# A change to a kernel

A Trainium2 kernel in Tile. Each change is traced through the code before it is run; then its result is given, and at the end why.

## The inputs

From the reference program:

~~~python
D_MODEL = 1024
BATCH = 1
SEQ = 2048
DEPTH = 1
N_META = 16
GRID_W = 64
HEAD_DIM = 64
N_Q_HEADS = 8
N_KV_HEADS = 2
GQA_GROUP = N_Q_HEADS // N_KV_HEADS
ATTN_WIDTH = N_Q_HEADS * HEAD_DIM
KV_WIDTH = N_KV_HEADS * HEAD_DIM
FOURIER_GROUPS = 8
FOURIER_GROUP_DIM = 64
FOURIER_WIDTH = FOURIER_GROUPS * FOURIER_GROUP_DIM
MIX_WIDTH = FOURIER_WIDTH + ATTN_WIDTH
IN_WIDTH = 2 * FOURIER_WIDTH + ATTN_WIDTH + 2 * KV_WIDTH + ATTN_WIDTH
SPLIT_POINTS = (FOURIER_WIDTH, 2 * FOURIER_WIDTH, 2 * FOURIER_WIDTH + ATTN_WIDTH,
                2 * FOURIER_WIDTH + ATTN_WIDTH + KV_WIDTH,
                2 * FOURIER_WIDTH + ATTN_WIDTH + 2 * KV_WIDTH)
Q_BLOCK = 128
ROPE_THETA = 10000.0
AXIS_ROT_DIM = HEAD_DIM // 2
AXIS_N_FREQ = AXIS_ROT_DIM // 2
EPS = 1e-6
CHUNK = 64
QBLK = 128
P_DIM = 256
MLA_HEADS = 8
Q_LORA = 256
KV_LORA = 128
NOPE_D = 64
ROPE_D = 32
V_D = 64
ML_HEADS = 4
ML_HD = 128
ML_W = ML_HEADS * ML_HD
CONV_K = 4
MIX_W = MLA_HEADS * V_D + ML_W
TOP_K = 2
def setup_inputs(seed=0):
    out = dict(first_inputs(seed))
    for name, value in second_inputs(seed + 1).items():
        if name != "x":
            out[name + "_2"] = value
    return out
def setup_inputs(seed=0):
    import zlib
    import numpy as np
    out = dict(_drawn_inputs(seed))
    spreads = {}
    factors = {'b_fmix': 3.063,
     'q_norm_g': 8.0,
     'k_norm_g': 8.0,
     'q_norm_g_2': 5.097,
     'kv_norm_g_2': 4.708,
     'b_igate_2': 64.0,
     'ml_skip_2': 12.637,
     'b_router_group_2': 55.755,
     'b_router_expert_2': 23.401,
     'norm_ple_g_2': 38.911,
     'conv_b_2': 6.967,
     'mh_norm_g_2': 6.497,
     'norm_ffn_g_2': 3.478}
    for name, (base, spread) in spreads.items():
        noise = np.random.default_rng([zlib.crc32(name.encode()), seed]).standard_normal(out[name].shape)
        drawn = base * np.exp(spread * noise) if base else spread * noise
        out[name] = __import__('jax').numpy.asarray(drawn.astype(out[name].dtype))
    for name, factor in factors.items():
        out[name] = (out[name] * factor).astype(out[name].dtype)
    return out
~~~

## The kernel

This version passes the check below. Parts that the changes do not touch are left out, as marked.

~~~python
import itertools
import math
from contextlib import ExitStack
import numpy as np
import concourse.bass as bass
import concourse.tile as tile
from concourse import mybir
from concourse.masks import make_identity
F32 = mybir.dt.float32
F32R = mybir.dt.float32r
BF = mybir.dt.bfloat16
I32 = mybir.dt.int32
# ... lines 13 to 15 left out
PSUM = bass.MemoryType.PSUM
# ... lines 17 to 20 left out
D = 1024
class Env:
    def __init__(self, nc, tc, dram):
        self.nc, self.tc, self.d = nc, tc, dram
        self.side = "left"
    def pool(self, name, bufs, **k):
        k.setdefault("side", self.side)
        return self.tc.tile_pool(name=name, bufs=bufs, reuse_waits="tile", **k)
    def flip(self):
        self.side = "right" if self.side == "left" else "left"
    def beside(self, gen):
        self.flip()
        next(gen)
        self.flip()
# ... lines 35 to 38 left out
    def constants(self, pool):
        nc = self.nc
        self.ident = pool.tile([128, 128], F32, name="ident")
# ... lines 42 to 48 left out
        self.cols = pool.tile([128, 3, 64], F32, name="cols")
# ... lines 50 to 52 left out
def split(e, hi, lo, src, scale=None, eng=None):
    nc = e.nc
    if scale is None:
        nc.scalar.activation(hi, src, AF.Copy)
        (eng or nc.vector).tensor_tensor(lo, src, f32(hi), op=ALU.subtract)
    else:
        nc.scalar.activation(hi, src, AF.Copy, scale=scale)
        nc.vector.scalar_tensor_tensor(lo, src, scale, f32(hi), op0=ALU.mult, op1=ALU.subtract)
# ... lines 61 to 81 left out
    return bass.AP(tensor=ap.tensor, offset=ap.offset, ap=[[0, p], [1, n]])
HEAD = 42
def phase_a(e, beside):
    nc, tc, d = e.nc, e.tc, e.d
    FIN = e.scratch("FIN", [L, 512])
    FG = e.scratch("FG", [512, S])
    AG = e.scratch("AG", [512, S])
# ... lines 89 to 93 left out
    with ExitStack() as st:
        pool = lambda n, b, **k: st.enter_context(e.pool(n, b, **k))
        cst = pool("a_cst", 1)
        wp = pool("a_w", 2)
        ld = pool("a_ld", 2)
# ... lines 99 to 101 left out
        early = st.enter_context(ExitStack())
# ... lines 103 to 106 left out
        gcol = cst.tile([128, 8], F32, name="gcol")
# ... lines 108 to 112 left out
        U = {}
# ... lines 114 to 117 left out
        def prep(t):
            n = NM if t == 16 else 128
            src = d["meta_tokens"] if t == 16 else x[t * 128:(t + 1) * 128, :]
# ... lines 121 to 127 left out
            if t == 16:
                hi, lo = mhi, mlo
            else:
# ... lines 131 to 134 left out
                hi, lo = (u[:, :, c:c + 128] for u in U[t // 4])
# ... lines 136 to 141 left out
        def qk_post(name, p, t, n, r0):
# ... lines 143 to 152 left out
            src = qn
            if t != 16:
# ... lines 155 to 166 left out
                src = t1
            pend.append((name, src, nh, n, r0))
        def qk_store():
            name, src, nh, n, r0 = pend.pop(0)
# ... lines 171 to 182 left out
        for half in range(2):
            toks = list(range(8 * half, 8 * half + 8)) + ([16] if half == 0 else [])
            for ci, (name, c0, cn) in enumerate(chunks):
                whi = wp.tile([128, 8, 512], F32R, name="whi")
                wlo = wp.tile([128, 8, 512], F32R, name="wlo")
                for k in range(8):
                    ws = ld.tile([128, 512], F32, name="ws", bufs=3)
                    nc.sync.dma_start(ws[:, :cn], w_in[k * 128:(k + 1) * 128, c0:c0 + cn])
                    split(e, whi[:, k, :cn], wlo[:, k, :cn], ws[:, :cn], gcol[:, k:k + 1])
                if name in ("fin", "kv", "q"):
                    for i, t in enumerate(toks):
                        n = NM if t == 16 else 128
                        if ci == 0:
                            ahead = toks[i + (2 if half == 0 else 4):][:1]
# ... lines 197 to 200 left out
                        if t == 16:
                            hi, lo = mhi, mlo
                        else:
                            c = (t % 4) * 128
                            hi, lo = (u[:, :, c:c + 128] for u in U[t // 4])
# ... lines 206 to 224 left out
                else:
                    dst = FG if name == "fg" else AG
                    for m in range(4):
                        for q in range(2 * half, 2 * half + 2):
# ... lines 229 to 235 left out
                            hi, lo = U[q]
# ... lines 237 to 243 left out
def rope1_table():
    rows = S // 64
# ... lines 246 to 281 left out
def fourier(e, psum, side):
    nc, d = e.nc, e.d
    FIN = e.scratch("FIN", [L, 512])
    FG = e.scratch("FG", [512, S])
    MIXT = e.scratch("MIXT", [1024, S])
    YD = e.scratch("YD", [22, 48 * 2, 512])
    with ExitStack() as st:
# ... lines 289 to 319 left out
        yield
        wk = pool("b_2", 2)
        for c in range(4):
# ... lines 323 to 325 left out
            for k2 in range(22):
# ... lines 327 to 332 left out
                yield
            frf = fr.rearrange("p r a b -> p r (a b)")
            for q in range(4):
# ... lines 336 to 343 left out
                yield
def phase_c(e, side):
    nc, tc, d = e.nc, e.tc, e.d
    AG = e.scratch("AG", [512, S])
# ... lines 348 to 355 left out
    with ExitStack() as st:
        other = "left" if side == "right" else "right"
        near = lambda n, b, **k: st.enter_context(e.pool(n, b, side=other, **k))
        far = lambda n, b, **k: st.enter_context(e.pool(n, b, side=side, **k))
        qp = [far("c_q0", 1)]
        kp = [far("c_k0", 1)]
        ld = far("c_ld", 1)
        hd = far("c_hd", 3)
        pmx = far("c_pmx", 2, space=PSUM)
        K = {}
        Q = {}
        def load_kv(g):
            kh = kp[g].tile([128, L], F32R, name="kh")
            kl = kp[g].tile([65, L], F32R, name="kl")
            for half in range(2):
                kf = ld.tile([128, L // 2], F32, name="kf")
                c = slice(half * (L // 2), (half + 1) * (L // 2))
# ... lines 373 to 377 left out
            vf = ld.tile([128, 17, 64], F32, name="vf")
# ... lines 379 to 382 left out
            for p, sl in ((128, slice(0, 16)), (NM, slice(16, 17))):
# ... lines 384 to 389 left out
        def load_q(u):
            h, b = divmod(u, NB)
            qf = ld.tile([64, QB], F32, name="qf", bufs=2)
# ... lines 393 to 402 left out
        def max_step(u, s):
# ... lines 404 to 407 left out
            if j < 4:
                nc.tensor.matmul(p, t1[:, i * 128:(i + 1) * 128], kh[:, j * 512:(j + 1) * 512], start=True, stop=True)
                nc.vector.reduce_max(mx[:, i, j:j + 1], p, axis=AX.X)
            else:
                nc.tensor.matmul(p[:, :NM], t1[:, i * 128:(i + 1) * 128], kh[:, S:L], start=True, stop=True)
                nc.vector.reduce_max(mx[:, i, j:j + 1], p[:, :NM], axis=AX.X)
        def max_done(u):
            t1, t2, ag, mx = Q[u]
            m = hd.tile([128, 8], F32, name="m")
            nc.vector.reduce_max(m, mx, axis=AX.X)
            return m
        def max_turn(u, m):
            t2 = Q[u][1]
            p = pmx.tile([128, 512], F32, name="pmx")
            nc.tensor.transpose(p[:8, :128], m, e.ident)
# ... lines 423 to 425 left out
        NU = 8 * NB
        load_kv(0)
        load_q(0)
        yield
        for s in range(40):
            max_step(0, s)
            yield
        max_turn(0, max_done(0))
        yield
        qp.append(far("c_q1", 1))
        beside = fourier(e, lambda: pmx.tile([128, 512], F32, name="pmx"), side)
        kp.append(near("c_k1", 1))
        qp.append(near("c_q2", 1))
# ... lines 439 to 445 left out
        def scores(u, i):
# ... lines 447 to 449 left out
            p = pss.tile([128, QB], F32, name="ps")
            for j in range(QB // 512):
                c = slice(j * 512, (j + 1) * 512)
# ... lines 453 to 455 left out
            nc.scalar.activation(pe[:n], p[:n], AF.Exp, scale=0.125)
# ... lines 457 to 461 left out
        def values(u, i, between):
# ... lines 463 to 467 left out
            for j in range(QB // 512):
                if j:
                    between()
                c = slice(j * 512, (j + 1) * 512)
# ... lines 472 to 474 left out
        def finish(u):
# ... lines 476 to 478 left out
            for j, acc in enumerate(A.pop(u)):
# ... lines 480 to 490 left out
        steps = [(u, i) for u in range(NU) for i in range(17)]
        todo = []
        turn = None
        def next_max(i):
            nonlocal turn
            if todo:
                max_step(*todo.pop(0))
                if not todo:
                    turn = i + 1, u + 1, max_done(u + 1)
        for n, (u, i) in enumerate(steps):
# ... lines 501 to 508 left out
            if n >= LAG:
                values(*steps[n - LAG], lambda: next_max(i))
            if turn and i == turn[0]:
                max_turn(*turn[1:])
                turn = None
            next_max(i)
            if i >= 13 or i % 4 == 3:
                next(beside, None)
                if i >= 14:
                    next(beside, None)
        for n in range(len(steps) - LAG, len(steps)):
            values(*steps[n], lambda: None)
        for _ in beside:
            pass
def load_split(*args, **kw):
    g = split_steps(*args, **kw)
    w = next(g)
# ... lines 526 to 553 stand in the diff
        pool = lambda n, b, **k: st.enter_context(e.pool(name + n, b, **k))
        if not early:
            op, wp = pool("o", 2), pool("w", 1)
        stage = pool("st", 2)
        ld = pool("ld", 2)
        mp = [pool("m0", 1)]
        if early:
            wp = pool("w", 1)
        ps = pool("ps", 2, space=PSUM)
        M = {}
        def load(t):
            mf = ld.tile([128, 8, 128], F32, name="mf")
            nc.sync.dma_start(mf, MIX.rearrange("(k p) s -> p k s", p=128)[:, :, t * 128:(t + 1) * 128])
            M[t] = mf
        def halve(t):
            mh = mp[t > 0].tile([128, 8, 128], F32R, name="mh")
            ml = mp[t > 0].tile([128, 8, 128], F32R, name="ml")
            split(e, mh, ml, M.pop(t))
            return mh, ml
        W = []
        for j in range(2):
            W.append(load_split(e, wp, stage, w, 1024, 512, f"w{j}", c0=j * 512))
            if j == 0:
                load(0)
                first = halve(0)
        load(1)
        if early:
            yield
# ... lines 582 to 584 left out
        mp.append(pool("m1", 2))
        xp = pool("x", 2)
# ... lines 587 to 591 left out
        for t in range(16):
            r = slice(t * 128, (t + 1) * 128)
            if t and t + 1 < 16:
                load(t + 1)
            mh, ml = halve(t) if t else first
            xt = xp.tile([128, D], F32, name="xt")
            nc.sync.dma_start(xt, res[r, :])
            p = ps.tile([128, D], F32, name="p")
            for j, (wh, wl) in enumerate(W):
# ... lines 601 to 606 left out
def phase_d(e):
# ... lines 608 to 621 left out
    yield from project_out(e, MIXT, d["w_out"][0], d["x"][0], d["final_g"], "d_", post, False)
def phase_e(e, then):
# ... lines 624 to 633 left out
    with ExitStack() as st:
        pool = lambda n, b, **k: st.enter_context(e.pool(n, b, **k))
        cst = pool("e_cst", 1)
        ld = pool("e_ld", 3)
# ... lines 638 to 641 left out
        wp = pool("e_w", 1)
        pt = pool("e_pt", 2, space=PSUM)
        pm = pool("e_pm", 3, space=PSUM)
        gcol = cst.tile([128, 8], F32, name="gcol")
        nc.sync.dma_start(gcol, d["norm_mix_g_2"][0].rearrange("(k p) -> p k", p=128))
# ... lines 647 to 652 left out
        for k in range(8):
            ws = ld.tile([128, 512], F32, name="ws")
            rows = w_in[k * 128:(k + 1) * 128]
            nc.sync.dma_start(ws[:, :416], rows[:, :416])
            nc.sync.dma_start(ws[:, 416:NT], rows[:, 1440:1448])
            split(e, th[:, k], tl[:, k], ws[:, :NT], gcol[:, k:k + 1])
        fh, fl = load_split(e, wp, ld, w_in, 1024, 1024, "f", gcol, 416)
        U = {}
        GB = 256
# ... lines 662 to 668 left out
        def prep(g):
            hi = ut.tile([128, 8, GB], F32R, name="uhi")
            lo = ut.tile([128, 8, GB], F32R, name="ulo")
            for i in range(GB // 128):
                t = g * (GB // 128) + i
                xt = ld.tile([128, D], F32, name="xt", bufs=2)
# ... lines 675 to 680 left out
                c = slice(i * 128, (i + 1) * 128)
                for j in range(2):
                    p = pt.tile([128, 4, 128], F32, name="pt")
                    for a in range(4):
                        nc.tensor.transpose(p[:, a, :], xt[:, (4 * j + a) * 128:(4 * j + a + 1) * 128], e.ident)
                    split(e, hi[:, 4 * j:4 * j + 4, c], lo[:, 4 * j:4 * j + 4, c], p)
            U[g] = (hi, lo)
        prep(0)
        pend = []
        def tm_store():
            t, cn = pend.pop(0)
            c = slice(t * 128, (t + 1) * 128)
            pp = pt.tile([128, 4, 128], F32, name="pt")
            for a in range(3):
                nc.tensor.transpose(pp[:, a, :], cn[:, a * 128:(a + 1) * 128], e.ident)
            nc.tensor.transpose(pp[:72, 3, :], cn[:, 384:456], e.ident)
# ... lines 697 to 703 left out
        for g in range(NG):
            if g + 1 < NG:
                prep(g + 1)
            else:
                e.beside(then)
            hi, lo = U.pop(g)
            for i in range(GB // 128):
                t = g * (GB // 128) + i
                c = slice(i * 128, (i + 1) * 128)
                p = pm.tile([128, 512], F32, name="pm")
                for k in range(8):
                    mm3(e, p[:, :NT], (hi[:, k, c], lo[:, k, c]), (th[:, k], tl[:, k]), k == 0, k == 7)
# ... lines 716 to 728 left out
                pend.append((t, cn))
                if len(pend) > 1:
                    tm_store()
            s = slice(g * GB, (g + 1) * GB)
# ... lines 733 to 735 left out
            for m in range(8):
                p = pm.tile([128, 512], F32, name="pm")
                c = slice(m * 128, (m + 1) * 128)
                for k in range(8):
                    mm3(e, p[:, :GB], (fh[:, k, c], fl[:, k, c]), (hi[:, k], lo[:, k]), k == 0, k == 7)
                ev = wk.tile([128, GB], F32, name="ev")
                if m < 4:
                    nc.vector.tensor_copy(xm[:, m, 3:], p[:, :GB])
                    nc.sync.dma_start(XM[c, s], xm[:, m, 3:])
                    nc.scalar.activation(ev, xm[:, m, 0:GB], AF.Identity, scale=taps[:, m, 0:1], bias=taps[:, m, 4:5])
# ... lines 746 to 757 left out
def phase_r(e):
    nc, tc, d = e.nc, e.tc, e.d
    CT = e.scratch("CT", [32, S])
    ST = e.scratch("ST", [32, S])
# ... lines 762 to 766 left out
        nc.sync.dma_start(pos, bass.AP(tensor=d["positions_2"].tensor, offset=d["positions_2"].offset, ap=[[0, 16], [256, 8], [1, 256]]))
# ... lines 768 to 790 left out
def phase_f(e, then):
# ... lines 792 to 796 left out
    ST = e.scratch("ST", [32, S])
# ... lines 798 to 802 left out
    GB = 512
    with ExitStack() as st:
        pool = lambda n, b, **k: st.enter_context(e.pool(n, b, **k))
        wp = pool("f_w", 1)
        wsp = pool("f_ws", 1)
        xp = [pool("f_x0", 1)]
        X = {}
        def load(g):
            c = slice(g * GB, (g + 1) * GB)
            xf = xp[0].tile([128, 3, GB], F32, name="xf")
            nc.sync.dma_start(xf[:, 0:2, :], CQN.rearrange("(k p) s -> p k s", p=128)[:, :, c])
            nc.sync.dma_start(xf[:, 2, :], CKN[:, c])
            xh = xp[g % 2].tile([128, 3, GB], F32R, name="xh")
            xl = xp[g % 2].tile([128, 3, GB], F32R, name="xl")
            split(e, xh, xl, xf)
            X[g] = xh, xl
        wq = [wp.tile([128, 2, 8, 128], F32R, name="wqh"), wp.tile([128, 2, 8, 128], F32R, name="wql")]
        wk_ = [wp.tile([128, 512], F32R, name="wkh"), wp.tile([128, 512], F32R, name="wkl")]
        wv = [wp.tile([128, 512], F32R, name="wvh"), wp.tile([128, 512], F32R, name="wvl")]
        for k in range(2):
            ws = wsp.tile([128, 768], F32, name="ws")
# ... lines 824 to 832 left out
        for k in range(2):
            ws = wsp.tile([128, 768], F32, name="ws")
# ... lines 835 to 843 left out
        ld = pool("f_ld", 2)
        wk = pool("f_wk", 2)
        ps = pool("f_ps", 6, space=PSUM)
        e.stage = ld
        for g in range(S // GB):
# ... lines 849 to 872 left out
            rows = lambda T: T.rearrange("(m p) s -> p m s", p=128)[:, :, c]
# ... lines 874 to 900 left out
def phase_g(e, then):
# ... lines 902 to 910 left out
    NU = 8 * NB
# ... lines 912 to 914 left out
    with ExitStack() as st:
# ... lines 916 to 925 left out
        late, early, neg = mrow[:, 0:128], mrow[:, 128:256], mrow[:, 256:320]
# ... lines 927 to 990 left out
        ld = top("g_ld", 1)
# ... lines 992 to 998 left out
        def max_step(u, s):
            i, k0, n, last = s
# ... lines 1001 to 1020 left out
        def scores(u, i):
            ka, kb, vh, vl = K[u // NB]
            t1, t2, t3, mx = Q[u]
            c0 = first_col(u, i)
            k = slice(i * 128, (i + 1) * 128)
            diag = i * 128 >= (u % NB) * QB
            p = pss.tile([128, QB], F32, name="ps")
# ... lines 1028 to 1043 left out
        def values(u, i):
# ... lines 1045 to 1048 left out
            c0 = first_col(u, i)
# ... lines 1050 to 1065 left out
        LEAD = 22
        REST = 20
        steps = [(u, i) for u in range(NU) for i in range(nkt(u))]
        queue = [(u, s) for u in range(NU) for s in max_steps(u)]
        beside = mlstm(e, top, lambda: pmx.tile([128, 512], F32, name="pmx"), len(steps) + LEAD - REST)
# ... lines 1071 to 1080 left out
        for n in range(-LEAD, len(steps) + LAG):
# ... lines 1082 to 1091 left out
            if beside and next(beside, True):
                beside = None
# ... lines 1094 to 1098 left out
NC = S // CL
def gates(e, pool):
# ... lines 1101 to 1106 left out
    ps = pool("hg_ps", 1, space=PSUM)
# ... lines 1108 to 1164 left out
    nc.scalar.activation(y, cm, AF.Exp, scale=-1.0, bias=mp)
# ... lines 1166 to 1175 left out
def mlstm(e, pool, psum, steps):
# ... lines 1177 to 1185 left out
    xp = pool("h_x", 3)
# ... lines 1187 to 1204 left out
    def load(x):
        ci, h0 = x
        t0 = ci * CL
        xm = xp.tile([128, 2, CL], F32, name="xm")
        xc = xp.tile([128, 2, CL], F32, name="xc")
        for T, w in ((XM, xm), (XC, xc)):
            nc.sync.dma_start(w, T[h0 * 128:(h0 + 2) * 128].rearrange("(h p) s -> p h s", p=128)[:, :, t0:t0 + CL])
        negm = xp.tile([128, 2, CL], F32, name="negm", bufs=2)
        wint = xp.tile([128, 2, CL], F32, name="wint", bufs=2)
        for T, w in ((MR, negm), (WI, wint)):
            nc.sync.dma_start(w, bass.AP(tensor=T.tensor, offset=T.offset + (h0 * NC + ci) * CL, ap=[[0, 128], [NC * CL, 2], [1, CL]]))
        R[x] = (xc, xm, negm, wint)
# ... lines 1217 to 1239 left out
    def turn(x):
        ci, h0 = x
        xc, xm, w, qs, ks, qw = R[x]
        p = pj()
        for i in range(2):
            nc.tensor.matmul(p[:, 0, i], xm[:, i], wm[:, 2, h0 + i, :], start=True, stop=True)
        for i in range(2):
            nc.tensor.transpose(p[:, 1, i], ks[:, i], e.ident)
        v1 = wk.tile([128, 2, 130], F32, name="v1")
        nc.gpsimd.memset(v1[:, :, 128:130], 1.0)
        nc.scalar.activation(v1[:, :, :128], p[:, 0], AF.Copy)
        kw = wk.tile([128, 2, CL], F32, name="kw")
        c = h0 * NC + ci
        ws = e.cols[:, 1, c:c + NC + 1:NC]
        V.tensor_mul(kw, p[:, 1], ws[:, :, None].to_broadcast([128, 2, CL]))
        R[x] = (xc, w, qs, ks, qw, v1, kw)
# ... lines 1256 to 1314 left out
    def gate(x):
# ... lines 1316 to 1318 left out
        for i in range(2):
            nc.tensor.transpose(p[:, 0, i], hm[:, i], e.ident)
# ... lines 1321 to 1326 left out
        r = slice(512 + h0 * 128, 512 + (h0 + 2) * 128)
        nc.sync.dma_start(MIX2[r].rearrange("(h p) s -> p h s", p=128)[:, :, ci * CL:(ci + 1) * CL], o)
    stages = (load, decay, project, turn, weigh, combine, divide, update, spread, norm, gate)
    after = (0, 3, 6, 8, 10, 12, 13, 14, 15, 17, 19)
    items = [(ci, h0) for ci in range(NC) for h0 in (0, 2)]
    plan = {}
    for k, x in enumerate(items):
        for f, a in zip(stages, after):
            plan.setdefault(k * (steps - 21) // len(items) + a, []).append((f, x))
    for n in range(max(plan) + 1):
        for f, x in plan.get(n, []):
            f(x)
        yield
def phase_i(e, route):
# ... lines 1341 to 1347 left out
    def post(wk, sm, pt, gb):
# ... lines 1349 to 1353 left out
        split(e, wr[:, :, :36], wr[:, :, 64:100], wf)
# ... lines 1355 to 1357 left out
        HH, HT = {}, {}
        e.psum = lambda: pt.tile([128, 4, 128], F32, name="pt").rearrange("p a b -> p (a b)")
        def turn(t):
            if t % 2 == 0:
                HT[0] = [wk.tile([128, 8, 256], F32R, name="hT" + n, bufs=1) for n in "hl"]
            h = HH.pop(t)
            c = slice((t % 2) * 128, (t % 2) * 128 + 128)
            for j in range(2):
                p = pt.tile([128, 4, 128], F32, name="pt")
                for i in range(4):
                    k = 4 * j + i
                    nc.tensor.transpose(p[:, i, :], h[:, k * 128:(k + 1) * 128], e.ident)
                split(e, HT[0][0][:, 4 * j:4 * j + 4, c], HT[0][1][:, 4 * j:4 * j + 4, c], p)
        def logits(t):
            hi, lo = HT[0]
            p = pt.tile([128, 4, 128], F32, name="pt").rearrange("p a b -> p (a b)")[:, :256]
            for k in range(8):
                full = lambda: nc.tensor.matmul(p[:100], wr[:, k], hi[:, k], start=k == 0, stop=k == 7)
                part = lambda: nc.tensor.matmul(p[:36], wr[:, k, :36], lo[:, k], start=False, stop=False)
# ... lines 1377 to 1382 left out
        def run(t, r, y):
# ... lines 1384 to 1392 left out
            if t > 0:
                turn(t - 1)
            if t and t % 2 == 0:
                logits(t - 2)
            if t in (1, 8, 16):
                e.beside(route)
        return run
    yield from project_out(e, MIX2, d["w_o_2"][0], X1, d["norm_ffn_g_2"], "i_", post, True)
def phase_j(e, keep):
# ... lines 1402 to 1405 left out
    T = 8
    pers = keep.enter_context(tc.tile_pool(name="pers", bufs=1, side=e.side))
# ... lines 1408 to 1411 left out
    e.tok = pers.tile([128, 2, 32], I32, name="tok")
    e.dst = pers.tile([128, 2, 32], I32, name="dst")
    e.tok2 = pers.tile([128, 16], I32, name="tok2")
    e.cnt = pers.tile([128, 32], F32, name="cnt")
    with ExitStack() as st:
        pool = lambda n, b, **k: st.enter_context(e.pool(n, b, **k))
        sb = pool("j_sb", 1)
        wk = pool("j_wk", 4)
        ps = pool("j_ps", 1, space=PSUM)
        f = lambda name, *shape, dt=F32: sb.tile([128] + list(shape), dt, name=name)
# ... lines 1422 to 1431 left out
        U = f("U", 128, dt=BF)
        nc.gpsimd.memset(U, 1.0)
        nc.gpsimd.affine_select(out=U, in_=U, pattern=[[1, 128]], compare_op=ALU.is_gt, fill=0.0, base=0, channel_multiplier=-1)
        on = f("on", 128, dt=BF)
        nc.gpsimd.memset(on, 1.0)
        def first_max(x, n, name):
            m = f(name + "m", T)
            V.reduce_max(m, x, axis=AX.X)
# ... lines 1440 to 1445 left out
            V.tensor_reduce(i, q, axis=AX.X, op=ALU.min)
# ... lines 1447 to 1452 left out
        pl = [ps.tile([128, 64], F32, name=f"pl{q}") for q in range(2)]
# ... lines 1454 to 1456 left out
        yield
        for half in range(2):
            ht = slice(half * T, (half + 1) * T)
# ... lines 1460 to 1462 left out
            for t in range(T):
                nc.tensor.transpose(p[:, t, :], lt[:36, t * 128:(t + 1) * 128], e.ident[:36, :36])
# ... lines 1465 to 1472 left out
            V.reduce_sum(gs, gx, axis=AX.X)
# ... lines 1474 to 1494 left out
            for s, i in enumerate((i1, i2)):
# ... lines 1496 to 1512 left out
            V.reduce_sum(e.rank[:, ht], pr, axis=AX.X)
# ... lines 1514 to 1521 left out
                    nc.tensor.matmul(pl[j], ro[:, j * 128:(j + 1) * 128], rhs[:, t, s], start=half == 0 and n == 0, stop=half == 1 and n == 2 * T - 1)
            if half == 0:
                yield
        v = f("v", 2, 2, 32)
        for j in range(2):
            V.tensor_copy(v[:, j], pl[j].rearrange("p (q c) -> p q c", q=2))
        list_indices(e, sb, v, e.tok, e.dst)
# ... lines 1529 to 1556 stand in the diff
                q = pm.tile([128, 512], F32, name="q", bufs=2)
# ... lines 1558 to 1566 stand in the diff
    a = sb.tile([128, 2, n], F32, name="li_a")
    z = sb.tile([128, 2, n], F32, name="li_z")
    ti = sb.tile([128, 2, n], I32, name="li_t")
    V.scalar_tensor_tensor(a, v[:, :, 0], 64.0, v[:, :, 1], op0=ALU.mult, op1=ALU.add)
    V.tensor_scalar(z, a, 0.0, 8192.0, op0=ALU.is_equal, op1=ALU.mult)
    V.tensor_scalar(a, a, -1.0, None, op0=ALU.add)
    V.tensor_add(z, z, a)
    V.tensor_copy(dst, z)
    V.tensor_scalar(a, a, 0.0, None, op0=ALU.max)
    V.tensor_copy(ti, a)
    V.tensor_scalar(tok, ti, 1, None, op0=ALU.arith_shift_right)
KW = 2
def phase_k(e, last):
    nc, tc, d = e.nc, e.tc, e.d
    HF = e.scratch("HF", [S, D])
    Y = e.scratch("Y", [2 * S, D])
    with ExitStack() as st:
# ... lines 1584 to 1621 stand in the diff
            nc.gpsimd.indirect_dma_start(out=xr, out_offset=None, in_=HF, in_offset=bass.IndirectOffsetOnAxis(ap=tok, axis=0))
            return xr
        def scatter(y, dst):
            nc.gpsimd.indirect_dma_start(out=Y, out_offset=bass.IndirectOffsetOnAxis(ap=dst, axis=0), in_=y, in_offset=None,
                                         bounds_check=2 * S - 1, oob_is_err=False)
        def turn(xr, hi, lo):
            for j in range(2):
                p = pt.tile([128, 4, 128], F32, name="pt")
                for i in range(4):
                    k = 4 * j + i
                    nc.tensor.transpose(p[:, i, :], xr[:, k * 128:(k + 1) * 128], e.ident)
                split(e, hi(j), lo(j), p)
        def tiles1():
            return [xp.tile([128, 8, 128], F32R, name="x" + h) for h in "hl"]
        def turn1(xr, x):
            turn(xr, lambda j: x[0][:, 4 * j:4 * j + 4], lambda j: x[1][:, 4 * j:4 * j + 4])
        def turn2(xr, x2):
            for j in range(2):
                p = pt.tile([128, 4, 128], F32, name="pt")
                for i in range(4):
                    k = 4 * j + i
                    nc.tensor.transpose(p[:, i, :], xr[:, k * 128:(k + 1) * 128], e.ident)
                pv = p.rearrange("p i (e c) -> p i e c", e=2)
                h, l = (x2[:, 4 * j:4 * j + 4, :, q, :] for q in range(2))
                split(e, h, l, pv)
        def tile_s():
            return op.tile([128, 256], F32, name="sg")
        def hidden(w, x, sg, beside=lambda k: None):
            g = pg.tile([128, 512], F32, name="g1")
            for k in range(8):
                mm3(e, g, (x[0][:, k], x[1][:, k]), (w[0][:, k], w[1][:, k]), k == 0, k == 7)
                beside(k)
            nc.scalar.activation(sg, g[:, :256], AF.Silu)
            nc.vector.tensor_mul(sg, sg, g[:, 256:])
        def both(out, x, hi, lo, start, stop):
            full = lambda: nc.tensor.matmul(out, x.rearrange("p q c -> p (q c)"), hi, start=start, stop=stop)
            part = lambda: nc.tensor.matmul(out[0:64], x[:, 0], lo, start=False, stop=False)
            for f in (part, full) if stop else (full, part):
                f()
        def hidden2(w, x2, i):
            g = pg.tile([128, 512], F32, name="g2")
            for k in range(8):
                both(g, x2[:, k, i], w[0][:, k], w[1][:, k], k == 0, k == 7)
            t = op.tile([64, 512], F32, name="t2", bufs=1)
            nc.scalar.activation(t, g[64:128], AF.Copy)
            nc.vector.tensor_add(t, t, g[0:64])
            sg = op.tile([64, 256], F32, name="sg2")
            nc.scalar.activation(sg, t[:, :256], AF.Silu)
            nc.vector.tensor_mul(sg, sg, t[:, 256:])
            return sg
        def out_a(sg):
            p = pt.tile([128, 4, 128], F32, name="pt")
            for i in range(2):
                nc.tensor.transpose(p[:, i, :], sg[:, i * 128:(i + 1) * 128], e.ident)
            a = [op.tile([128, 2, 128], F32R, name="a" + n) for n in "hl"]
            split(e, a[0], a[1], p[:, 0:2])
            return a
        def out_b(w, a, dst):
            yp = py.tile([128, D], F32, name="py")
            for j in range(2):
                c = slice(j * 512, (j + 1) * 512)
                for k in range(2):
                    mm3(e, yp[:, c], (a[0][:, k], a[1][:, k]), (w[0][:, k, c], w[1][:, k, c]), k == 0, k == 1)
            y = op.tile([128, D], F32, name="y")
            nc.scalar.activation(y[:, :512], yp[:, :512], AF.Copy)
            nc.vector.tensor_copy(y[:, 512:], yp[:, 512:])
            scatter(y, dst)
        def out2_a(sg):
            p = pt.tile([128, 4, 128], F32, name="pt")
            for i in range(2):
                nc.tensor.transpose(p[:, i, :64], sg[:, i * 128:(i + 1) * 128], e.ident[:64, :64])
            a = op.tile([128, 2, 2, 64], F32R, name="a2")
            split(e, a[:, :, 0], a[:, :, 1], p[:, 0:2, :64])
            return a
        def out2_b(w, a, dst):
            yp = py.tile([128, D], F32, name="py")
            for j in range(2):
                c = slice(j * 512, (j + 1) * 512)
                for k in range(2):
                    both(yp[:, c], a[:, k], w[0][:, k, c], w[1][:, k, c], k == 0, k == 1)
            y = op.tile([64, D], F32, name="y2", bufs=1)
            nc.scalar.activation(y, yp[64:128], AF.Copy)
            nc.vector.tensor_add(y, y, yp[0:64])
            scatter(y, dst)
# ... lines 1706 to 1713 stand in the diff
        turn2(gather(e.tok2[:, 0:1], "xr2", 1), x2)
        G = {1: gather(e.tok[:, 0, 1:2], "xr")}
        RT = e.scratch("RT", [256])
        nc.sync.dma_start(RT.rearrange("(o n) -> o n", o=1), e.iota[0:1, :])
        nb = sb.tile([1, 65], I32, name="nb")
        nf = sb.tile([1, 65], F32, name="nf")
        nc.vector.tensor_scalar(nf[:, :32], e.cnt[0:1, :], 63.0, None, op0=ALU.add)
        nc.vector.reduce_max(nf[:, 32:33], nf[:, :32], axis=AX.X)
# ... lines 1722 to 1725 left out
        with tc.If(most > 1):
            with tc.For_i(0, 32) as x:
                n = nc.values_load(nb[0:1, bass.ds(x, 1)], min_val=0, max_val=17)
                with tc.For_i(1, n) as j:
                    xj = sb.tile([128, 2], F32, name="xj")
                    for i, r in enumerate((x, j)):
                        a = RT[bass.ds(r, 1)]
                        nc.sync.dma_start(xj[:, i:i + 1], bass.AP(tensor=a.tensor, offset=a.offset, ap=[[0, 128], [1, 1]]))
# ... lines 1734 to 1742 left out
                    for i in range(32):
                        ro = xp.tile([128, 128], BF, name="ro")
                        nc.vector.tensor_scalar(ro, e.iota[:, :128], rj[:, i:i + 1], None, op0=ALU.is_equal)
                        nc.tensor.matmul(p[:, 0, :2], ro, rhs[:, i], start=i == 0, stop=i == 31)
                    v = sb.tile([128, 2, 2, 1], F32, name="v")
                    nc.vector.tensor_copy(v[:, 0, :, 0], p[:, 0, :2])
                    nc.vector.tensor_copy(v[:, 1, :, 0], p[:, 0, :2])
# ... lines 1750 to 1770 stand in the diff
                if k == TURN and x < 31:
                    turn1(G[x + 1], X[x + 1])
                if k == OUT2 and second:
                    a2.append(out2_a(sg2))
# ... lines 1775 to 1810 stand in the diff
    WT = e.scratch("WT", [S, 2])
    PP = e.scratch("PP", [S, D])
    out = d["out"]
# ... lines 1814 to 1827 stand in the diff
        nc.sync.dma_start(wt, WT.rearrange("(t p) c -> p t c", p=128))
        x0 = pool("l_x0", 1)
        XT, HT = {}, {}
# ... lines 1831 to 1837 stand in the diff
        pt = pool("l_pt", 2, space=PSUM)
        pm = pool("l_pm", 1, space=PSUM)
        def head(t):
            r = slice(t * 128, (t + 1) * 128)
            x = XT.pop(t, None)
            if x is None:
                x = ld.tile([128, D], F32, name="x", bufs=4)
                (nc.gpsimd if t < 4 else nc.sync).dma_start(x, X2[r, :])
            yy = ld.tile([128, 2, D], F32, name="yy")
# ... lines 1847 to 1855 left out
        def turn(t, j):
            x = XT[t][0]
            if j == 0:
                HT[t] = [wk.tile([128, 8, 128], F32R, name=n) for n in ("hh", "hl")]
            hh, hl = HT[t]
            p = pt.tile([128, 4, 128], F32, name="pt")
            for i in range(4):
                k = 4 * j + i
                nc.tensor.transpose(p[:, i, :], x[:, k * 128:(k + 1) * 128], e.ident)
            split(e, hh[:, 4 * j:4 * j + 4], hl[:, 4 * j:4 * j + 4], p)
        for t in range(2):
            head(t)
        for j in range(2):
            turn(0, j)
        for t in range(16):
            r = slice(t * 128, (t + 1) * 128)
            hh, hl = HT.pop(t)
            x, rs = XT.pop(t)
            pp = ld.tile([128, D], F32, name="pp")
            (nc.gpsimd if t < 2 else nc.sync).dma_start(pp, PP[r, :])
            pg = pm.tile([128, D], F32, name="pg", bufs=2)
            for j in range(2):
                if t + 1 < 16:
                    turn(t + 1, j)
                o = slice(j * 512, (j + 1) * 512)
                for k in range(8):
                    mm3(e, pg[:, o], (hh[:, k], hl[:, k]), (wg[0][:, k, o], wg[1][:, k, o]), k == 0, k == 7)
            if t + 2 < 16:
                head(t + 2)
            sg = wk.tile([128, D], F32, name="sg")
            nc.scalar.activation(sg, pg, AF.Sigmoid, scale=rs)
            nc.vector.tensor_mul(sg, sg, pp)
            nc.gpsimd.tensor_tensor(sg, sg, x, op=ALU.add)
            ss = sm.tile([128, 1], F32, name="ss")
            junk = wk.tile([128, D], BF, name="junk", bufs=1)
            nc.scalar.activation(junk, sg, AF.Square, accum_out=ss)
            rstd_pow(e, ss, D)
            nc.vector.scalar_tensor_tensor(sg, sg, ss, gb, op0=ALU.mult, op1=ALU.mult)
            nc.sync.dma_start(out[0, r, :], sg)
LATE = 11
def body(e):
    tc = e.tc
    with tc.tile_pool(name="consts", bufs=1) as cp:
        e.constants(cp)
        e.flip()
        phase_r(e)
        e.flip()
        attention = phase_c(e, "left" if e.side == "right" else "right")
        phase_a(e, attention)
        e.flip()
        for _ in attention:
            pass
        for _ in phase_d(e):
            pass
        e.flip()
        with ExitStack() as st:
            route = phase_j(e, st)
            out = phase_i(e, route)
            latent = phase_g(e, out)
            heads = phase_f(e, latent)
            phase_e(e, heads)
            for rest in (heads, latent, out):
                e.flip()
# ... lines 1919 to 1933 stand in the diff
                pass
            e.flip()
            for _ in last:
                pass
def shape_constants():
    m1, m2, m3 = fourier_tables()
    return {"rope1": rope1_table(), "dft1": m1, "dft2": m2, "dft3": m3,
            "freq": np.repeat(np.array(FREQ, np.float32), 8)[:, None].copy()}
def kernel(**inputs):
# ... lines 1943 to 1946 left out
    for name, a in list(inputs.items()) + list(shape_constants().items()):
        a = np.ascontiguousarray(np.asarray(a))
        arrays["in_" + name] = a
        dram[name] = nc.dram_tensor("in_" + name, list(a.shape), mybir.dt.from_np(a.dtype), kind="ExternalInput").ap()
# ... lines 1951 to 1955 left out
~~~

## The check

Each version is built for the chip and then run in the instruction-level simulator with its race detector on. The run must end, and the outputs must be finite and agree with the reference within bounds. A version can fail by a data race, a semaphore race, a deadlock, NaN or inf, wrong values, a read of memory that it has not written, or a refusal by the build. The simulator fills memory that was never written with NaN and refuses most reads of bytes that still belong to an earlier tile. Tile gives a tile its slot at its first write; tiles of one tag take their slots in the order in which the code first writes them, while other ready work may be reordered; a deadlock over slots is found when the kernel is built.

## Change 1, to the kernel above

~~~diff
--- before.py
+++ after.py
@@ -526,28 +526,35 @@
     for _ in g:
         pass
     return w
-def split_steps(e, pool, stage, src, rows, cols, name, scale=None, c0=0, step=512, bufs=None, stage_name="ws", eng=None, ahead=0):
+def split_steps(e, pool, stage, src, rows, cols, name, scale=None, c0=0, step=512, bufs=None, stage_name="ws", eng=None):
     nc = e.nc
     nk = rows // 128
     hi = pool.tile([128, nk, cols], F32R, name=name + "h")
     lo = pool.tile([128, nk, cols], F32R, name=name + "l")
-    parts = [(k, c, min(step, cols - c)) for c in range(0, cols, step) for k in range(nk)]
-    staged = []
-    def load():
-        k, c, n = parts[len(staged)]
-        ws = stage.tile([128, step], F32, name=stage_name, bufs=bufs)
-        nc.sync.dma_start(ws[:, :n], src[k * 128:(k + 1) * 128, c0 + c:c0 + c + n])
-        staged.append(ws[:, :n])
-    for _ in range(ahead):
-        load()
     yield hi, lo
-    for i, (k, c, n) in enumerate(parts):
-        if len(staged) == i:
-            load()
-        split(e, hi[:, k, c:c + n], lo[:, k, c:c + n], staged[i], None if scale is None else scale[:, k:k + 1], eng)
-        if ahead and len(staged) < len(parts):
-            load()
-        yield
+    for c in range(0, cols, step):
+        n = min(step, cols - c)
+        for k in range(nk):
+            ws = stage.tile([128, step], F32, name=stage_name, bufs=bufs)
+            nc.sync.dma_start(ws[:, :n], src[k * 128:(k + 1) * 128, c0 + c:c0 + c + n])
+            split(e, hi[:, k, c:c + n], lo[:, k, c:c + n], ws[:, :n], None if scale is None else scale[:, k:k + 1], eng)
+            yield
+def load_raw(e, pool, src, rows, cols, name):
+    w = pool.tile([128, rows // 128, cols], F32, name=name)
+    n = max(1, 2048 // cols)
+    for k in range(0, rows // 128, n):
+        e.nc.sync.dma_start(w[:, k:k + n], src.rearrange("(k p) c -> p k c", p=128)[:, k:k + n])
+    return w
+def split_raw(e, pool, raw, name, scale=None, step=512):
+    nk, cols = raw.shape[1:]
+    hi = pool.tile([128, nk, cols], F32R, name=name + "h")
+    lo = pool.tile([128, nk, cols], F32R, name=name + "l")
+    yield hi, lo
+    for c in range(0, cols, step):
+        c = slice(c, c + step)
+        for k in range(nk):
+            split(e, hi[:, k, c], lo[:, k, c], raw[:, k, c], None if scale is None else scale[:, k:k + 1])
+            yield
 def project_out(e, MIX, w, res, g, name, post, early):
     nc, tc, d = e.nc, e.tc, e.d
     with ExitStack() as st:
@@ -1529,28 +1536,35 @@
         V.tensor_copy(e.tok2[0:64], e.tok[0:64, 1, 0:32:2])
         V.tensor_copy(e.tok2[64:128], e.tok[64:128, 1, 1:32:2])
         yield
-def embed(e, tiles, side):
+def load_embed(e, pool, tiles):
+    w = load_raw(e, pool, e.d["w_ple_2"][0], 256, 1024, "wq")
+    x = pool.tile([128, len(tiles), 256], F32, name="xq")
+    e.nc.sync.dma_start(x, e.d["p_2"][0, 0, tiles.start * 128:tiles.stop * 128].rearrange("(t p) c -> p t c", p=128))
+    return w, x
+def embed(e, tiles, loaded, side):
     with ExitStack() as st:
         pool = lambda n, b, **k: st.enter_context(e.pool(n, b, **k))
         nc, d = e.nc, e.d
         PP = e.scratch("PP", [S, D])
         wp = pool("m_w", 1)
-        ld = pool("m_ld", 3)
         wk = pool("m_wk", 2)
         pt = pool("m_pt", 2, space=PSUM, side=side)
         pm = pool("m_pm", 1, space=PSUM, side=side)
-        w = load_split(e, wp, ld, d["w_ple_2"][0], 256, 1024, "wq")
-        yield
-        def tile_of(t):
-            r = slice(t * 128, (t + 1) * 128)
-            x = ld.tile([128, 256], F32, name="x")
-            nc.sync.dma_start(x, d["p_2"][0, 0, r, :])
+        parts = split_raw(e, wp, loaded[0], "wq")
+        w = next(parts)
+        def turn(t):
             p = pt.tile([128, 2, 128], F32, name="pt")
             for i in range(2):
-                nc.tensor.transpose(p[:, i, :], x[:, i * 128:(i + 1) * 128], e.ident)
+                nc.tensor.transpose(p[:, i, :], loaded[1][:, t - tiles.start, i * 128:(i + 1) * 128], e.ident)
             h = wk.tile([128, 2, 128], F32R, name="h")
             l = wk.tile([128, 2, 128], F32R, name="l")
             split(e, h, l, p)
+            return h, l
+        x = turn(tiles[0])
+        for _ in parts:
+            pass
+        for t in tiles:
+            (h, l), x = x, turn(t + 1) if t + 1 in tiles else None
             y = wk.tile([128, D], F32, name="y")
             for j in range(2):
                 o = slice(j * 512, (j + 1) * 512)
@@ -1558,9 +1572,8 @@
                 for k in range(2):
                     mm3(e, q, (h[:, k], l[:, k]), (w[0][:, k, o], w[1][:, k, o]), k == 0, k == 1)
                 nc.scalar.activation(y[:, o], q, AF.Copy)
-            nc.sync.dma_start(PP[r, :], y)
-        for t in tiles:
-            tile_of(t)
+            nc.sync.dma_start(PP[t * 128:(t + 1) * 128, :], y)
+            yield
 def list_indices(e, sb, v, tok, dst):
     V = e.nc.vector
     n = v.shape[3]
@@ -1584,38 +1597,38 @@
         pool = lambda n, b, **k: st.enter_context(e.pool(n, b, **k))
         early = st.enter_context(ExitStack())
         far = lambda n, b: st.enter_context(e.pool(n, b, side="left" if e.side == "right" else "right"))
-        slots = [(early.enter_context(e.pool("k_w0", 1)), far("k_d0", 1))]
-        stg = early.enter_context(e.pool("k_st", 10))
-        slots.append((far("k_w1", 1), far("k_d1", 1)))
+        slots = [early.enter_context(e.pool("k_w0", 1)), far("k_w1", 1)]
+        W, WD = ([[p.tile([128, k, c], F32R, name=n + h) for h in "hl"] for p in ps]
+                 for n, k, c, ps in (("g", 8, 512, slots), ("d", 2, 1024, slots[1:] * 2)))
+        stg = early.enter_context(e.pool("k_sg", 4))
+        std = far("k_sd", 1)
         op = far("k_y", 2)
         xp = far("k_x", 2)
         sb = far("k_sb", 1)
         pt = pool("k_pt", 2, space=PSUM)
         pg = pool("k_pg", 1, space=PSUM)
         py = pool("k_py", 2, space=PSUM)
-        def stage(x, late=None):
-            w = []
-            for name, k, c in (("w_gate_e_2", 4, 256), ("w_up_e_2", 4, 256), ("w_down_e_2", 1, 1024)):
-                for h in range(2):
-                    s = late[h] if late and k == 1 else stg.tile([128, k, c], F32, name="s")
-                    nc.sync.dma_start(s, x(d[name][0]).rearrange("(k p) c -> p k c", p=128)[:, h * k:(h + 1) * k])
-                    w.append(s)
-            return w
-        def tiles(slot, which):
-            shape = ([128, 8, 512], [128, 2, 1024])[which]
-            return [slots[slot][which].tile(shape, F32R, name="gd"[which] + h) for h in "hl"]
+        def load_in(x):
+            s = [stg.tile([128, 8, 256], F32, name="sg") for _ in range(2)]
+            for to, name in zip(s, ("w_gate_e_2", "w_up_e_2")):
+                nc.sync.dma_start(to, x(d[name][0]).rearrange("(k p) c -> p k c", p=128))
+            return s
+        def load_down(x):
+            s = std.tile([128, 2, 1024], F32, name="sd")
+            nc.sync.dma_start(s, x(d["w_down_e_2"][0]).rearrange("(k p) c -> p k c", p=128))
+            return s
         def split_in(w, s):
             for i in range(2):
+                c = slice(i * 256, i * 256 + 256)
                 for k in range(0, 8, KW):
-                    c, f = slice(i * 256, i * 256 + 256), s[2 * i + k // 4][:, k % 4:k % 4 + KW]
                     k = slice(k, k + KW)
-                    split(e, w[0][:, k, c], w[1][:, k, c], f)
+                    split(e, w[0][:, k, c], w[1][:, k, c], s[i][:, k])
                     yield
         def split_down(w, s):
             for k in range(2):
                 for c in range(0, 1024, 512):
                     c = slice(c, c + 512)
-                    split(e, w[0][:, k, c], w[1][:, k, c], s[4 + k][:, 0, c], eng=nc.gpsimd)
+                    split(e, w[0][:, k, c], w[1][:, k, c], s[:, k, c], eng=nc.gpsimd)
                     yield
         def gather(tok, name, bufs=2):
             xr = xp.tile([128, D], F32, name=name, bufs=bufs)
@@ -1706,8 +1719,8 @@
         def all_of(g):
             for _ in g:
                 pass
-        ST = {0: stage(lambda t: t[0])}
-        W, WD, SG = {0: tiles(0, 0)}, {}, {}
+        SG = {}
+        ST, SD = {x: load_in(lambda t: t[x]) for x in range(2)}, {}
         all_of(split_in(W[0], ST[0]))
         X, x2 = {0: tiles1()}, xp.tile([128, 8, 2, 2, 64], F32R, name="x2", bufs=1)
         turn1(gather(e.tok[:, 0, 0:1], "xr"), X[0])
@@ -1750,21 +1763,21 @@
                     tok = sb.tile([128, 2, 1], I32, name="tok")
                     dst = sb.tile([128, 2, 1], I32, name="dst")
                     list_indices(e, sb, v, tok, dst)
-                    sj = stage(lambda t: t[bass.ds(x, 1)].rearrange("o r c -> (o r) c"))
-                    wj, dj, tj, gj = tiles(1, 0), tiles(1, 1), tiles1(), tile_s()
-                    all_of(split_in(wj, sj))
-                    all_of(split_down(dj, sj))
+                    this = lambda t: t[bass.ds(x, 1)].rearrange("o r c -> (o r) c")
+                    all_of(split_in(W[1], load_in(this)))
+                    all_of(split_down(WD[1], load_down(this)))
+                    tj, gj = tiles1(), tile_s()
                     turn1(gather(tok[:, 0], "xr"), tj)
-                    hidden(wj, tj, gj)
-                    out_b(dj, out_a(gj), dst[:, 0])
+                    hidden(W[1], tj, gj)
+                    out_b(WD[1], out_a(gj), dst[:, 0])
         def block(x, second):
-            steps = itertools.chain(split_down(WD[x], ST[x]), split_in(W[x + 1], ST[x + 1]) if x < 31 else ())
+            steps = itertools.chain(split_down(WD[x % 2], SD[x]), split_in(W[(x + 1) % 2], ST[x + 1]) if x < 31 else ())
             parts = lambda n: [next(steps, None) for _ in range(n)]
             if x:
                 a = out_a(SG[x - 1])
             parts(2)
             if second:
-                sg2 = hidden2(W[x], x2, x % 2)
+                sg2 = hidden2(W[x % 2], x2, x % 2)
                 parts(2)
             a2 = []
             def beside(k):
@@ -1775,36 +1788,35 @@
                 if k == TURN2 and x % 2 == 1 and x < 31:
                     turn2(G2[x // 2 + 1], x2)
                 parts(1)
-            hidden(W[x], X[x], SG[x], beside)
+            hidden(W[x % 2], X[x], SG[x], beside)
             if x:
-                out_b(WD[x - 1], a, e.dst[:, 0, x - 1:x])
+                out_b(WD[(x - 1) % 2], a, e.dst[:, 0, x - 1:x])
             parts(16)
             if second:
-                out2_b(WD[x], a2[0], e.dst[0:64, 1, x:x + 1])
+                out2_b(WD[x % 2], a2[0], e.dst[0:64, 1, x:x + 1])
             if x == 31:
-                out_b(WD[x], out_a(SG[x]), e.dst[:, 0, x:x + 1])
+                out_b(WD[x % 2], out_a(SG[x]), e.dst[:, 0, x:x + 1])
         G2 = {}
         for x in range(32):
+            SD[x] = load_down(lambda t: t[x])
+            if x + 2 < 32:
+                ST[x + 2] = load_in(lambda t: t[x + 2])
+                G[x + 2] = gather(e.tok[:, 0, x + 2:x + 3], "xr")
+                if x % 2 == 0:
+                    G2[x // 2 + 1] = gather(e.tok2[:, x // 2 + 1:x // 2 + 2], "xr2", 1)
             if x < 31:
-                late = [xp.tile([128, 1, D], F32, name=n, bufs=b) for n, b in (("xr", 2), ("xr2", 1))] if x == 30 else None
-                ST[x + 1] = stage(lambda t: t[x + 1], late)
-                W[x + 1], X[x + 1] = tiles((x + 1) % 2, 0), tiles1()
+                X[x + 1] = tiles1()
             else:
                 early.close()
                 next(last)
-            if x + 2 < 32:
-                G[x + 2] = gather(e.tok[:, 0, x + 2:x + 3], "xr")
-                if x % 2 == 0:
-                    G2[x // 2 + 1] = gather(e.tok2[:, x // 2 + 1:x // 2 + 2], "xr2", 1)
-            WD[x], SG[x] = tiles(x % 2, 1), tile_s()
+            SG[x] = tile_s()
             n = nc.values_load(nb[0:1, 33 + x:34 + x], min_val=0, max_val=33)
             with tc.If(n > 1) as full:
                 block(x, True)
             with full.Else():
                 block(x, False)
 TURN, OUT2, TURN2 = 2, 6, 4
-AHEAD = 4
-def phase_l(e):
+def phase_l(e, tiles):
     nc, tc, d = e.nc, e.tc, e.d
     X2 = e.scratch("X2", [S, D])
     Y = e.scratch("Y", [2 * S, D])
@@ -1814,14 +1826,11 @@
     with ExitStack() as st:
         pool = lambda n, b, **k: st.enter_context(e.pool(n, b, **k))
         wp = pool("l_w", 1)
-        stg = pool("l_st", AHEAD)
+        e.late = load_embed(e, wp, tiles)
         gcol = wp.tile([128, 8], F32, name="gcol")
         nc.sync.dma_start(gcol, d["norm_ple_g_2"][0].rearrange("(k p) -> p k", p=128))
-        parts = split_steps(e, wp, stg, d["w_ple_gate_2"][0], 1024, 1024, "wg", gcol, ahead=AHEAD)
-        wg = next(parts)
+        raw = load_raw(e, wp, d["w_ple_gate_2"][0], 1024, 1024, "wg")
         yield
-        for _ in parts:
-            pass
         gb = wp.tile([128, D], F32, name="gb")
         nc.sync.dma_start(gb, bcast_row(d["final_norm_g_2"], 128, D))
         wt = wp.tile([128, 16, 2], F32, name="wt")
@@ -1831,7 +1840,10 @@
         for t in range(2):
             XT[t] = x0.tile([128, D], F32, name=f"x{t}")
             nc.sync.dma_start(XT[t], X2[t * 128:(t + 1) * 128, :])
-        yield
+        parts = split_raw(e, pool("l_s", 1), raw, "wg", gcol)
+        wg = next(parts)
+        for _ in parts:
+            yield
         ld = pool("l_ld", 2)
         wk = pool("l_wk", 2)
         sm = pool("l_sm", 4)
@@ -1919,15 +1931,18 @@
                 for _ in rest:
                     pass
             e.flip()
-            for _ in embed(e, range(0, LATE), "right"):
-                pass
+            with e.pool("m_ld", 1) as ld:
+                for _ in embed(e, range(0, LATE), load_embed(e, ld, range(0, LATE)), "right"):
+                    pass
             for _ in route:
                 pass
             e.flip()
-            last = phase_l(e)
+            last = phase_l(e, range(LATE, 16))
             phase_k(e, last)
-            rest = embed(e, range(LATE, 16), "left")
-            e.beside(rest)
+            e.flip()
+            rest = embed(e, range(LATE, 16), e.late, "left")
+            next(rest)
+            e.flip()
             next(last)
             e.flip()
             for _ in rest:
~~~

### Trace

1. The diff, in order.
   - `split_steps` loses `ahead` and loads each part before its split.
   - `load_raw` and `split_raw` are new: an F32 tile in one buffer, then hi/lo tiles `name+"h"` and `name+"l"`.
   - `embed` takes `loaded`, turns one tile ahead, and yields per tile.
   - `phase_k` pools become `k_w0` (early), `k_w1` (far), `k_sg` (4) and `k_sd` (1). `W` and `WD` become lists of two pairs made once, and `load_in`/`load_down` replace `stage`.
   - The overflow loop uses `W[1]`, `WD[1]`. `block` indexes by `x % 2`.
   - The `x` loop loads `SD[x]`, `ST[x + 2]`, `G[x + 2]`, `G2` ahead.
   - `phase_l` loads `e.late` and the raw weight, then splits from a new pool `l_s`.
   - `body` passes the loaded tiles and changes the flips.

2. `split_steps`: does any remaining caller pass `ahead`? The only printed one was `phase_l`, now rewritten. Each `ws` is written by its DMA and then read by `split`. Closed.

3. `load_raw` with rows 256, cols 1024: n = 2048 // 1024 = 2, one DMA of k 0:2, the whole `[128, 2, 1024]`. With 1024 rows, n = 2 gives k = 0, 2, 4, 6, so all eight k are written. `split_raw` with cols 1024 covers c = 0:512 and 512:1024. Every byte of hi and lo is written before use as long as the generator is exhausted.

4. `embed`: with tiles 0..10, `turn(0)` reads `loaded[1][:, 0]`; `turn(t + 1)` stops at 10 because 11 is not in the range. For 11..15 the index is t - 11 = 0..4, within five columns. `parts` is drained before the first `mm3`. Tags `h` and `l` have two slots, `turn(t+1)` takes the second while tile t is held, and t+2 waits only for t's matmuls. PSUM `pt` is released by `split`. That holds.

5. Staging in `phase_k`: `sg` is `[128, 8, 256]` F32, 8192 bytes, four slots. `ST[0]` and `ST[1]` take all four. `split_in(W[0], ST[0])` reads the first pair before any other load, so two slots free. The overflow loop takes two and gives them back. At x = 0, `ST[2]` takes two while `ST[1]` waits for block 0. At x = 15, `ST[17]` takes what `ST[15]` left after block 14, with `ST[16]` held. At x = 29 comes `ST[31]`, the last. No cycle here.

6. Gathers: `xr` has two slots. `G[0]` was turned before the loop and `G[1]` is held. The overflow loop needs one. At x = 0 `G[2]` takes the free slot; `turn1(G[1])` in block 0 frees one for `G[3]`. `xr2` has one slot: `G2[1]` is requested at x = 0 after the first `turn2`, and consumed in block 1; `G2[2]` at x = 2. The last is x = 28, column 15 of `tok2`, in bounds. `SD[x]` has one slot, read out in block x before `SD[x + 1]`. Closed.

7. The persistent weights. The lines are
   `slots = [early.enter_context(e.pool("k_w0", 1)), far("k_w1", 1)]` and
   `W, WD = ([[p.tile([128, k, c], F32R, name=n + h) for h in "hl"] for p in ps] for n, k, c, ps in (("g", 8, 512, slots), ("d", 2, 1024, slots[1:] * 2)))`.
   For "g", ps is `[k_w0, k_w1]`: `W[0]` and `W[1]` hold `gh`, `gl` in separate pools, each once. For "d", `slots[1:] * 2` is `[k_w1, k_w1]`. So `WD[0]` asks `k_w1` for `dh`, `dl`, and `WD[1]` asks `k_w1` for `dh`, `dl` again. The two pairs are different tile objects.

8. Do the two `dh` tiles get two slots? The pool has bufs = 1, no `bufs=` is passed, and the name is the same string, so they are one tag with one slot. Bytes agree: `k_w1` holds gh + gl = 32768 and dh + dl = 16384, one down pair only, where the old code had `k_d0` and `k_d1` at 16384 each. Is the sharing harmless, as in a rotating tile? A rotating tile is finished before its successor is first written. Here both objects are written and read alternately up to x = 31.

9. First writes in code order. The overflow body under `tc.If(most > 1)` has `split_down(WD[1], load_down(this))`, so `WD[1]` takes the `dh` and `dl` slots. Next, block 0 runs `split_down(WD[x % 2], SD[x])` with x = 0: the first write of `WD[0]`, which needs the slots that `WD[1]` holds.

10. When is `WD[1]` released? After all its accessors. These include block 1 (`split_down(WD[1], SD[1])`), `out_b(WD[(x - 1) % 2], ...)` in block 2 with x = 2, and on to `out_b(WD[x % 2], ...)` at x = 31. Block 0's write of `WD[0]` therefore waits for accesses in block 31. Does anything let block 31 go before block 0? Block 2 reads `WD[1]` yet also writes `WD[0]` again, and the If blocks contain engine work on the same tiles `W[0]`, `W[1]`, `SG`, each a discrete unit. Block 1 reads `WD[0]` through `out_b(WD[0], a, ...)` for expert 0, which needs block 0's write, and that block also holds accesses to `WD[1]`. So `WD[1]`'s release needs block 1, block 1 needs `WD[0]` written, and `WD[0]` needs the release: a closed cycle.

11. Would another order of first writes help? If `WD[0]` came first, its last use in block 31 (`out_b(WD[30 % 2])`) would depend on blocks that write `WD[1]`, the same cycle mirrored. It does not depend on input data, since the slot assignment is made at build.

12. The remaining places. `W[0]` in `early` is last read in block 30 (`hidden(W[0], ...)`); `early.close()` comes at x = 31, which uses `W[1]` and far `WD`. `next(last)` then loads `e.late` and `raw`: 8192 + 5120 + 32768 bytes against 65536 freed. `phase_l` later drains `parts` before `head` and the matmuls. `e.late` is set there before `embed` takes it. Nothing earlier fails. Staging falls from 40 KiB to 32 + 8 KiB, and no space refusal is seen.

13. Forecast: steps 7 to 10 give a slot wait that no schedule can satisfy, found while the kernel is built, before any value is computed. A reading of stale or mixed down weights would need both tiles to share the slot at once, which Tile does not grant. The expected failure is the deadlock over the single `dh`/`dl` slots of `k_w1`.

Verdict before the run: it deadlocks (chance of passing: 4 in 100).

### Result

The version deadlocked.

~~~text
DeadlockException: Deadlock detected!
Tile xr2_29756 (needed by I-29759, InstDMACopy from kernel.py::1635) is waiting for a slot of tag 'xr2' (without tag= or offset=, a tile's tag is its name) of pool 'k_x' (bufs=1); all of that tag's slots are held by xr2_29268.
Tile xr_29470 (needed by I-29473, InstDMACopy from kernel.py::1635) is waiting for a slot of tag 'xr' (without tag= or offset=, a tile's tag is its name) of pool 'k_x' (bufs=2); all of that tag's slots are held by xr_28965, xr_29264.
Tile dh_28874 (needed by I-29289, BassTileConditionalBlock from kernel.py::1814) is waiting for a slot of tag 'dh' (without tag= or offset=, a tile's tag is its name) of pool 'k_w1' (bufs=1); all of that tag's slots are held by dh_28876.
Tile sd_29464 (needed by I-29465, InstDMACopy from kernel.py::1618) is waiting for a slot of tag 'sd' (without tag= or offset=, a tile's tag is its name) of pool 'k_sd' (bufs=1); all of that tag's slots are held by sd_29258.
Tile sg_29466 (needed by I-29468, InstDMACopy from kernel.py::1614) is waiting for a slot of tag 'sg' (without tag= or offset=, a tile's tag is its name) of pool 'k_sg' (bufs=4); all of that tag's slots are held by sg_28906, sg_28907, sg_29260, sg_29261.
If the tiles on a line above must be live at the same time, raise bufs= for their tag or give some of them another tag.
  line 1967, in kernel: with tile.TileContext(nc) as tc:
~~~

## Trying a fix

Steps 7 to 10 found it. Pool `k_w1` (bufs=1) grants tag `dh` to dh_28876, which is `WD[1]`; dh_28874, `WD[0]`, waits at I-29289, block 0's conditional block. The `xr2`, `xr`, `sd` and `sg` waits queue behind it. `dh` and `dl` each need two slots.

~~~diff
--- before.py
+++ after.py
@@ -1599,6 +1599,6 @@
         far = lambda n, b: st.enter_context(e.pool(n, b, side="left" if e.side == "right" else "right"))
         slots = [early.enter_context(e.pool("k_w0", 1)), far("k_w1", 1)]
-        W, WD = ([[p.tile([128, k, c], F32R, name=n + h) for h in "hl"] for p in ps]
-                 for n, k, c, ps in (("g", 8, 512, slots), ("d", 2, 1024, slots[1:] * 2)))
+        W, WD = ([[p.tile([128, k, c], F32R, name=n + h, bufs=b) for h in "hl"] for p in ps]
+                 for n, k, c, b, ps in (("g", 8, 512, 1, slots), ("d", 2, 1024, 2, slots[1:] * 2)))
         stg = early.enter_context(e.pool("k_sg", 4))
         std = far("k_sd", 1)
~~~

With two slots each for `dh` and `dl`, both down pairs can live through block 31, while `gh` and `gl` keep one per pool. The patch adds 16384 bytes per partition to `k_w1`. Weights and staging then total 139264 bytes, equal to the old layout, though the far side gains 8192. The other waits should clear as the blocks advance. The main risk is a fault hidden later, likely in the fuller `phase_l` layout. Chance of passing: 85 in 100.

The patched version passed the check.

The run confirms that two `dh` and two `dl` slots clear the build's deadlock; the patched version was not run on a chip. The patch cures the fault for the check and keeps the whole change, at 16384 more bytes per partition in `k_w1`. The explicit `bufs=1` for the gate pair changes nothing. That the `phase_l` layout is fuller was a likely reading that rests partly on left-out lines; no space refusal came.

## Why change 1 failed

The rule is in the message: without `tag=` or `offset=`, a tile's tag is its name, and that tag's tiles in one pool share its bufs. Tiles that must be live together therefore need a slot each.

Before the change, `slots` paired each weight pool with a down pool of its own, `k_d0` and `k_d1`, and every expert asked for fresh tiles, so a down pair was finished before its successor in the same pool was first written.

On a chip. The build stops while the instructions are being ordered, so no program exists and nothing reaches a chip.

The trace in hindsight. The forecast before the run was right. Steps 7 to 10 decided it: they found one name and one slot for two long-lived pairs, and that the overflow body writes `WD[1]` before block 0 writes `WD[0]`.

Step 12 is false in "Staging falls from 40 KiB to 32 + 8 KiB": the old ten tiles of 4096 bytes make 40 KiB, and 32 + 8 is also 40 KiB, so nothing falls.

Steps 5 and 6 found no cycle in `sg`, `sd`, `xr` and `xr2`. The message lists waits on all four, but the patched version keeps the printed order of their loads and it passes, so they follow from the `dh` wait. Step 2 covers only the printed callers of `split_steps`.

To carry over. When rotating tiles are replaced by persistent ones made in a comprehension, count for each pool how many tiles of one name are live together and compare with bufs. Where a list repeats a pool, as `slots[1:] * 2` does, and the tiles made from it are live together, they need distinct names or tags, or more slots.
